# A change to a kernel

A Trainium2 kernel in raw Bass. Each change is traced through the code before it is run; then its result is given, and at the end why.

## The inputs

From the reference program:

~~~python
D_MODEL = 1024
BATCH = 1
SEQ = 1024
DEPTH = 1
RET_HEADS = 4
RET_DK = 64
RET_DV = 128
RET_QK = RET_HEADS * RET_DK
RET_V = RET_HEADS * RET_DV
CHUNK = 128
FOX_HEADS = 8
FOX_DH = 64
FOX_W = FOX_HEADS * FOX_DH
Q_BLOCK = 128
D_FF = -(-8 * D_MODEL // (3 * 256)) * 256
ROPE_BASE = 10000.0
EPS = 1e-6
IN_SIZES = (RET_QK, RET_QK, RET_V, RET_V, FOX_W, FOX_W, FOX_W, FOX_HEADS, D_MODEL, D_MODEL)
IN_COLS = sum(IN_SIZES)
ROPE_THETA = 10000.0
RMS_EPS = 1e-6
NEG_INF = -1e30
MLA_HEADS = 8
MLA_Q_RANK = 256
MLA_KV_RANK = 128
MLA_NOPE_DIM = 64
MLA_ROPE_DIM = 32
MLA_V_DIM = 64
MLA_QK_DIM = MLA_NOPE_DIM + MLA_ROPE_DIM
MLA_WIDTH = MLA_HEADS * MLA_V_DIM
DIL_CONFIGS = ((128, 1), (512, 4), (2048, 16))
DIL_GROUPS = len(DIL_CONFIGS)
DIL_HEADS_PER_GROUP = 8
DIL_HEAD_DIM = 64
DIL_HEADS = DIL_GROUPS * DIL_HEADS_PER_GROUP
DIL_QKV_WIDTH = DIL_HEADS * DIL_HEAD_DIM
DIL_WIDTH = DIL_HEADS_PER_GROUP * DIL_HEAD_DIM
IN_WIDTH = sum(IN_SPLITS)
def setup_inputs(seed=0):
    out = dict(first_inputs(seed))
    for name, value in second_inputs(seed + 1).items():
        if name != "x":
            out[name + "_2"] = value
    return out
def setup_inputs(seed=0):
    import zlib
    import numpy as np
    out = dict(_drawn_inputs(seed))
    spreads = {}
    factors = {'g_mix': 3.223,
     'g_ret_norm': 8.0,
     'g_fox_q': 8.0,
     'g_fox_k': 8.0,
     'g_ffn': 4.223,
     'attn_norm_g_2': 8.0,
     'b_gate_2': 22.437,
     'mla_q_norm_g_2': 8.0,
     'mla_kv_norm_g_2': 8.0,
     'final_norm_g_2': 2.669}
    for name, (base, spread) in spreads.items():
        noise = np.random.default_rng([zlib.crc32(name.encode()), seed]).standard_normal(out[name].shape)
        drawn = base * np.exp(spread * noise) if base else spread * noise
        out[name] = __import__('jax').numpy.asarray(drawn.astype(out[name].dtype))
    for name, factor in factors.items():
        out[name] = (out[name] * factor).astype(out[name].dtype)
    return out
~~~

## The kernel

This version passes the check below. Parts that the changes do not touch are left out, as marked.

~~~python
from contextlib import ExitStack
import numpy as np
import concourse.bass as bass
from concourse import mybir
F32 = mybir.dt.float32
F32R = mybir.dt.float32r
I32 = mybir.dt.int32
ACT = mybir.ActivationFunctionType
ALU = mybir.AluOpType
AX = mybir.AxisListType.X
P = 128
S = 1024
D = 1024
NT = S // P
KT = D // P
HALF = 512
D_FF = 2816
FT = D_FF // P
EPS = 1e-6
NEG = -1e30
RH = 4
MLA_SCALE = 96 ** -0.5
# ... lines 23 to 33 left out
def constants():
    c = np.zeros((P, N_CONST), np.float32)
    def put(name, a):
        at, n = CONST[name]
# ... lines 38 to 51 left out
    scale = np.empty((P, 2 * RH))
# ... lines 53 to 67 left out
def weight_units(w):
    units = []
    def unit(*blocks):
        a = np.concatenate(blocks, 1)
        units.append(np.pad(a, ((0, 0), (0, HALF - a.shape[1]))))
    def rows(a, k, c, n):
        return a[P * k:P * k + P, c:c + n]
    w1, w2 = w["w_in"][0], w["w_in_2"][0]
# ... lines 76 to 97 left out
    for c in range(FT):
        blocks = [rows(w[n][0], k, P * c, P) for n in ("w_gate", "w_up") for k in range(KT)]
        for b in range(0, 16, 4):
            unit(*blocks[b:b + 4])
    plain(w["w_down"][0], FT)
# ... lines 103 to 113 stand in the diff
    for h in range(8):
        blocks = [np.concatenate([rows(w2, k, C2[n] + 512 * g + 64 * h, 64) for n in ("q", "k")], 1)
                  for g in range(3) for k in range(KT)]
        blocks += [rows(w2, k, (C2["z_mla"] if h < 4 else C2["z_dil"]) + P * (h % 4), P) for k in range(KT)]
# ... lines 118 to 124 left out
class Line:
    def __init__(self, sem, steps, loops=False):
        self.sem, self.steps, self.per, self.loops, self.n = sem, steps, len(steps), loops, 0
        self.pos = {s: k + 1 for k, s in enumerate(steps)}
        assert len(self.pos) == self.per, "a step's name is not unique"
    def start(self, eng):
        if self.loops:
            eng.sem_inc(self.sem, self.per)
    def at(self, step, i=0):
        return i * self.per + (self.pos[step] + self.per if self.loops else self.pos[step])
    def did(self, ins, step):
        assert self.steps[self.n % self.per] == step, (step, self.steps[self.n % self.per])
        self.n += 1
        ins.then_inc(self.sem, 1)
    def wait(self, eng, step, i=0):
        eng.wait_ge(self.sem, self.at(step, i))
    def wait_before(self, eng, step, i=0):
        eng.wait_ge(self.sem, self.at(step, i) - self.per)
def flat(*parts):
    out = []
    for x in parts:
        out += [x] if isinstance(x, str) else list(x)
    return out
def build_two_blocks(nc, x, g_mix, b_forget, g_ret, g_fq, g_fk, g_ffn, pos, g_attn, b_gate,
                     g_mq, g_mkv, g_final, consts, stream, out, stop=None, dbg=None):
    root = ExitStack()
    with root:
        def sb(name, shape, dt=F32, scope=root):
            return scope.enter_context(nc.sbuf_tensor(name, shape, dt))
        def sem(name):
            return root.enter_context(nc.semaphore(name))
        def scratch(name, shape):
            return nc.dram_tensor(name, shape, F32, kind="Internal").ap()
# ... lines 158 to 163 left out
        ps = root.enter_context(nc.psum_tensor("ps", [P, 8, HALF], F32))
        raw = sb("raw", [P, 2, HALF])
        wh = sb("wh", [P, 2, HALF], F32R)
        wl = sb("wl", [P, 2, HALF], F32R)
# ... lines 168 to 171 left out
        identr = sb("identr", [P, P], F32R)
# ... lines 173 to 177 left out
        w_hi, w_split, begun = sem("w_hi"), sem("w_split"), sem("units_begun")
# ... lines 179 to 186 left out
        def use_unit(pe, u):
            pe.wait_ge(w_split, u + 3)
        def gemm_tokens(pe, units, n, u0, bank_free, line, steps, xh=hth, xl=htl, ready=None):
            last = units[-1][-1]
            for j, blocks in enumerate(units):
                use_unit(pe, u0 + j)
                for k, c in blocks:
# ... lines 194 to 196 left out
                    for t in range(NT):
                        if first:
                            bank_free(t)
                        for q, (a, b) in enumerate(((xh, wh), (xh, wl), (xl, wh))):
                            ins = nc.tensor.matmul(ps[:, t, 0:n], a[:, k, P * t:P * t + P], b[:, j % 2, c:c + n],
                                                   start=first and q == 0, stop=final and q == 2)
                            if (k, c) == blocks[0] and t == 0 and q == 0:
                                ins.then_inc(begun, 1)
                        if final:
                            line.did(ins, steps[t])
        def gemm_features(pe, blocks, u0, bank_free, line):
            for n, (ah, al, k, bank, first, step) in enumerate(blocks):
# ... lines 209 to 213 left out
                for half in range(2):
                    for q, (w, a) in enumerate(((wh, ah), (wl, ah), (wh, al))):
# ... lines 216 to 218 left out
                        if n % 4 == 0 and half == 0 and q == 0:
                            ins.then_inc(begun, 1)
                if step:
                    line.did(ins, step)
        def feature_step(pe, u, k, bank, line, step, halves=(0, 1)):
# ... lines 224 to 234 left out
        def feature_block(pe, u, bank, line, step, after=None):
# ... lines 236 to 239 left out
        class NormStage:
            def __init__(self, name, scope, gain, final=False, X=None, source=None):
# ... lines 242 to 252 left out
                lo = [[f"lo{t}.{h}" for h in range(2)] if not final else [] for t in range(NT)]
# ... lines 254 to 265 left out
            def act(self, act, tile_ready):
# ... lines 267 to 273 left out
                self.a.did(nc.scalar.activation(self.r[:, 0, :], self.ss[:, 0, :], ACT.Sqrt,
                                                scale=1.0 / D, bias=EPS), "sqrt")
# ... lines 276 to 325 left out
        class Retention:
            def __init__(self, scope):
# ... lines 328 to 367 left out
            def act(self, act):
# ... lines 369 to 399 left out
                a.did(nc.scalar.activation(self.stat[:, 1, :], self.stat[:, 0, :], ACT.Sqrt,
                                           scale=1.0 / 128, bias=EPS), "sqrt")
# ... lines 402 to 416 left out
            def dve(self, dve):
# ... lines 418 to 421 left out
                x1, x2 = z[:, :, :, 0, :], z[:, :, :, 1, :]
                T = [self.T[:, k, :].rearrange("p (t h n) -> p t h n", t=NT, h=8) for k in range(4)]
# ... lines 424 to 440 left out
                for c in range(NT):
# ... lines 442 to 445 left out
                    v.wait(dve, f"mask{c}")
                    v.did(nc.vector.tensor_tensor(self.sl[:], self.sf[:], self.sh[:], ALU.subtract), f"sl{c}")
                    if c < NT - 1:
# ... lines 449 to 456 left out
                        v.wait(dve, f"add{c}")
# ... lines 458 to 480 left out
            def pe(self, pe, u0):
# ... lines 482 to 484 left out
                gemm_tokens(pe, k8, HALF, u0 + 8, lambda t: a.wait(pe, f"z{t}"), p, [f"gv{t}" for t in range(NT)])
# ... lines 486 to 490 left out
                st = dict(h=self.sth, l=self.stl)
# ... lines 492 to 498 left out
                for c in range(NT):
# ... lines 500 to 505 left out
                    if c < NT - 1:
                        operands(c + 1)
                        if c:
                            v.wait(pe, f"add{c - 1}")
# ... lines 510 to 535 left out
        class KeyTile:
            def __init__(self, kt, at, mask=None):
                self.kt, self.at, self.mask = kt, at, mask
        class Unit:
# ... lines 540 to 546 stand in the diff
                N = self.N = self.HEADS * len(units)
                self.units = [units[n % 2] for n in range(N)]
                self.tiles = [(n, j) for n, u in enumerate(self.units) for j in range(len(u.tiles))]
                G = self.n_tiles = len(self.tiles)
                self.first = [self.tiles.index((n, 0)) for n in range(N)]
                self.last = [self.first[n] + len(u.tiles) - 1 for n, u in enumerate(self.units)]
                self.slots = range(start, G + 4)
# ... lines 554 to 563 stand in the diff
                        line += names
                    self.max_uses += self.max_guests(s)
                    for n, t in self.maxima_at(s):
                        steps_p.append(f"mx{n}.{t}")
# ... lines 568 to 580 left out
                self.a, self.v, self.p = (Line(sem(f"{name}_{e}"), x) for e, x in (("act", steps_a), ("dve", steps_v), ("pe", steps_p)))
                self.stored = sem(name + "_stored")
            def at(self, d, s):
                return [h for h in range(self.HEADS) if self.per * h + d == s]
# ... lines 585 to 593 left out
                return [n for n in range(self.N) if s == self.last[n]]
            def alloc(self, scope):
                n = self.name
                self.Vh = sb(n + "_vh", [P, NT, self.HEADS, 65], F32R, scope)
# ... lines 598 to 610 stand in the diff
                    self.max_first(pe)
                else:
                    line, _, step = self.max_uses[k - 1]
                    (self.a if line == "a" else self.v).wait(pe, step)
            def saved(self, eng):
                eng.wait_ge(self.stored, 64)
            def act(self, act):
# ... lines 618 to 630 stand in the diff
                        u = self.units[n]
                        p.wait(act, f"r{n}")
                        a.did(nc.scalar.activation(self.row(n // 2, slice(u.q0, u.q0 + HALF)), ps[0:1, self.MAX, :], ACT.Copy), f"row{n}")
                    for n in self.ended(s - 1):
                        p.wait(act, f"pv{self.last[n]}")
# ... lines 636 to 640 left out
                            v.wait(act, f"on{n}")
                            act.dma_start(heads_dram[self.branch][n // 4], self.OT[:]).then_inc(self.stored, 16)
            def dve(self, dve):
# ... lines 644 to 654 stand in the diff
                        p.wait(dve, "mx%d.%d" % due[-1])
                    for n, t in due:
                        keys, _ = self.units[n].maxima[t]
# ... lines 658 to 663 left out
                    for n in self.ended(s - 3):
# ... lines 665 to 668 left out
                        v.did(nc.vector.tensor_tensor(self.OT[64 * hh:64 * hh + 64, u.q0:u.q0 + HALF], self.OS[0:64, n % 2, :],
                                                      ps[0:64, self.OUT + n % 2, :], ALU.mult), f"on{n}")
            def pe(self, pe, u0):
# ... lines 672 to 683 stand in the diff
                        pairs = self.score_pairs(n // 2, slice(P * kt.kt, P * kt.kt + P), slice(u.q0 + kt.at, u.q0 + HALF))
# ... lines 685 to 691 stand in the diff
                        u, kt, h = self.units[n], self.units[n].tiles[j], n // 2
                        if j == 0:
                            if n >= 2:
                                v.wait(pe, f"on{n - 2}")
                            else:
# ... lines 697 to 703 stand in the diff
                        p.did(nc.tensor.matmul(ps[0:65, o, kt.at:HALF], self.Vh[:, kt.kt, h, :], lo, start=False, stop=final), f"pv{s}")
                    self.pe_prep(pe, s, u0)
                    for m, (n, t) in enumerate(self.maxima_at(s)):
                        u = self.units[n]
                        keys, mask = u.maxima[t]
# ... lines 709 to 735 left out
        class Fox(Streamed):
            MX_AT, ROW_AT, NEWTON = ((-7, -6, -5, -4), (-1, -1, -1, 0)), (-2, 4), 3
            V_BANKS = (0, 1, 6, 7)
            STEPS = (2, 0, 1, 2, 2, 2, 2, 1, 1, 1, 2)
            def __init__(self, scope):
                ts = range(NT)
                self.causal_t = sb("fox_causal_t", [P, P], F32R, scope)
                units = [self.unit(qb) for qb in (1, 0)]
                self.V_ORDER = (2, 3, 0, 1, 4, 5, 6, 7)
                def prep(s):
# ... lines 746 to 770 left out
                self.loaded, self.causal_set, self.fixed = sem("fox_loaded"), sem("fox_causal_set"), sem("fox_fixed")
            def unit(self, qb):
                tiles = [KeyTile(k, max(0, P * (k - 4 * qb)), self.causal_t[:] if k >= 4 * qb else None) for k in range(4 * qb + 4)]
                return Unit(0, HALF * qb, HALF, tiles, [(P * (4 * qb + t + 1), causal_r[:]) for t in range(4)])
# ... lines 775 to 781 left out
            def projected(self):
                return ps[:, self.PROJ:self.PROJ + 2, :].rearrange("p a b -> p (a b)")
            def v_pair(self, T, b):
                return T[:, 2 * b:2 * b + 2, 4:8, 0:64]
            def v_bank(self, b):
                return ps[:, self.V_BANKS[b], :].rearrange("p (t h d) -> p t h d", t=2, h=4)
# ... lines 788 to 795 left out
            def act_first(self, act):
                a, v, p = self.a, self.v, self.p
                act.dma_start(self.bf[:], b_forget[0].partition_broadcast(P)).then_inc(self.loaded, 16)
                for half, g in ((0, g_fq), (1, g_fk)):
                    act.dma_start(self.gcol[64 * half:64 * half + 64, :], g.rearrange("a p -> p a"), allow_slow_non_contiguous=True).then_inc(self.loaded, 16)
# ... lines 801 to 804 left out
                act.wait_ge(self.fixed, 8)
# ... lines 806 to 814 left out
            def act_prep(self, act, s):
                a, v, p = self.a, self.v, self.p
                copy = lambda out, x: nc.scalar.activation(out, x, ACT.Copy)
# ... lines 818 to 937 left out
            def project(self, pe, s, u0):
                a, v, p = self.a, self.v, self.p
                for h in range(self.HEADS):
                    o = s - (-9 if h == 1 else self.per * h - 24)
                    steps = (2,) * 8 if h == 1 else self.STEPS
                    if 0 <= o < len(steps):
                        for n in range(sum(steps[:o]), sum(steps[:o + 1])):
                            if n == 0:
                                if h:
                                    a.wait(pe, f"x.{h - 1}")
                                else:
                                    v.wait(pe, "vl3")
                            feature_step(pe, u0 + (12 + 2 * h if h else 8), n // 2, self.PROJ, p, f"g.{h}", (n % 2,))
# ... lines 951 to 1001 left out
            def __init__(self, name, scope, branches, bias):
                self.bias = bias
                self.br = branches
                self.OTh = sb(name + "_oth", [P, 8, S], F32R, scope)
                self.OTl = sb(name + "_otl", [P, 8, S], F32R, scope)
                self.M = sb(name + "_m", [P, KT, S], F32, scope)
                self.sg = sb(name + "_sg", [P, S], F32, scope)
                self.mm = sb(name + "_mm", [P, S], F32, scope)
                self.bg = sb(name + "_bg", [P, 16], F32, scope)
                self.a = Line(sem(name + "_act"), ["g0", "g1"], loops=True)
                self.v = Line(sem(name + "_dve"), ["m0", "m1", "sum"], loops=True)
                self.p = Line(sem(name + "_pe"), ["a0", "a1", "y0", "y1"], loops=True)
                self.ch, self.cl = sem(name + "_mh"), sem(name + "_ml")
                self.loaded = sem(name + "_loaded")
# ... lines 1016 to 1067 left out
            def __init__(self, scope, merge):
                self.m = merge
                self.R = sb("heads_raw", [P, 8, S], F32, scope)
                self.inn = [sem(f"heads_in{k}") for k in range(8)]
                self.hi, self.lo = sem("heads_hi"), sem("heads_lo")
# ... lines 1073 to 1086 left out
            def __init__(self, scope, merge):
                self.m = merge
                self.R = sb("gate_r", [P, 4, S], F32, scope)
                self.Z = sb("gate_z", [P, 4, S], F32, scope)
                self.inn = [sem(f"gate_in{q}") for q in range(4)]
                self.gated, self.hi, self.lo = sem("gate_gated"), sem("gate_hi"), sem("gate_lo")
# ... lines 1093 to 1114 left out
        class OutProjection:
            def __init__(self, name, norm, merge, source):
                self.norm, self.merge, self.source = norm, merge, source
                self.loaded, self.stored = sem(name + "_loaded"), sem(name + "_stored")
                self.v = Line(sem(name + "_dve"), [f"x{c}.{t}" for c in range(2) for t in range(NT)])
                self.p = Line(sem(name + "_pe"), [f"g{c}.{t}" for c in range(2) for t in range(NT)])
# ... lines 1121 to 1138 left out
        class FeedForward:
            def __init__(self, scope, norm):
                self.norm = norm
                self.FF = sb("ff", [P, FT, S], F32, scope)
                with ExitStack() as over:
                    self.g = sb("ff_gate", [P, 2, HALF * 2], F32, over)
                self.a = Line(sem("up_act"), ["s0", "s1"], loops=True)
                self.v = Line(sem("up_dve"), ["m0", "m1"], loops=True)
                self.p = Line(sem("up_pe"), ["g0", "u0", "g1", "u1"], loops=True)
# ... lines 1148 to 1173 left out
        class Down:
            def __init__(self, scope, ff, x_dram):
                self.ff, self.x_dram = ff, x_dram
                self.fh, self.fl = hth, htl
                self.X = sb("down_x", [P, NT, D], F32, scope)
                self.hi, self.lo, self.kdone = sem("down_hi"), sem("down_lo"), sem("down_kdone")
                self.full, self.added = sem("down_full"), sem("down_added")
                self.loaded, self.stored = sem("down_loaded"), sem("down_stored")
# ... lines 1182 to 1209 left out
            def pe(self, pe, u0):
                def step(i, s, c, first=False, final=False):
# ... lines 1212 to 1239 left out
        def rope(dve, line, i, prefix, x1, x2, cos, sin, t1, t2, loops=True):
# ... lines 1241 to 1251 left out
        class Latent:
            def __init__(self, scope, scope_ct):
# ... lines 1254 to 1265 left out
                self.a = Line(sem("lat_act"), flat("cos", "sin", [f"z{t}" for t in ts], "sq", "sqrt0", "sqrt1", ["th" + x for x in tr]))
                self.v = Line(sem("lat_dve"), flat(
                    "pf", "ang", "r0", "r1", "r2", "r3", "r4", "r5", "r6", "c0", "c1", "c2", "c3",
                    "s0", "s1", "rec", "n0", "n1", "g", "kcopy", rope_steps("k"), ["tl" + x for x in tr]))
                self.p = Line(sem("lat_pe"), flat([f"g{t}" for t in ts], ["tq" + x for x in tr]))
            def act(self, act):
                a, v, p = self.a, self.v, self.p
                act.dma_start(self.pi[:], pos.rearrange("a (t p) -> p (a t)", p=P), allow_slow_non_contiguous=True).then_inc(self.loaded, 16)
                act.dma_start(self.G[:, 0:256], g_mq[0].partition_broadcast(P)).then_inc(self.loaded, 16)
                act.dma_start(self.G[:, 256:384], g_mkv[0].partition_broadcast(P)).then_inc(self.loaded, 16)
# ... lines 1276 to 1290 left out
            def dve(self, dve):
                a, v, p = self.a, self.v, self.p
                ts, tt = nc.vector.tensor_scalar, nc.vector.tensor_tensor
                W = self.w
                dve.wait_ge(self.loaded, 48)
                def chain(ins, step):
                    v.did(ins, step)
                    v.wait(dve, step)
# ... lines 1299 to 1336 left out
            def pe(self, pe, u0):
# ... lines 1338 to 1340 left out
                v.wait(pe, "g")
                for w in range(3):
                    for h in range(2):
                        for t in range(4):
# ... lines 1345 to 1366 stand in the diff
            def score_pairs(self, h, keys, cols):
                b = h % 2
                return ((self.Kh[0:97, b, keys], self.Qh[0:97, b, cols]), (self.Kl[0:96, b, keys], self.Qh[0:96, b, cols]),
# ... lines 1370 to 1379 stand in the diff
                return ps[:, self.v_bank(j, b), :].rearrange("p (t h d) -> p t h d", t=2, h=4)
# ... lines 1381 to 1413 stand in the diff
                    ts(st1[:, :, 64 + 16 * q:80 + 16 * q], rope2[:, 0, :, 32:48], 1.0, None, ALU.mult).then_inc(self.staged, 1)
                for q, f in enumerate((-1.0, 1.0)):
# ... lines 1416 to 1509 stand in the diff
        class Dilated:
            HEADS, SLOTS, RING, LEAD = 8, 10, (2, 3, 0), 2
            PAIRS0 = ((0, 7), (1, 2), (3, 4), (5, 6))
            def __init__(self, scope):
# ... lines 1514 to 1549 left out
                self.a = Line(sem("dil_act"), flat(
# ... lines 1551 to 1554 left out
                self.v = Line(sem("dil_dve"), flat(
# ... lines 1556 to 1558 left out
                self.p = Line(sem("dil_pe"), flat(
# ... lines 1560 to 1565 left out
                self.masks_in, self.masks, self.fixed = sem("dil_masks_in"), sem("dil_masks"), sem("dil_fixed")
# ... lines 1567 to 1594 left out
            def pieces(self, g, tile, at):
                if g == 0:
                    q0, q1 = max(P * tile - 64, 0), min(P * tile + 192, S)
# ... lines 1598 to 1632 left out
            def projected(self, g):
                return ps[:, self.bank(g):self.bank(g) + 2, :].rearrange("p a b -> p (a b)")
# ... lines 1635 to 1755 left out
            def dve(self, dve):
# ... lines 1757 to 1780 left out
                def second(s, g):
# ... lines 1782 to 1784 left out
                    X = self.rotated(s, g)
# ... lines 1786 to 1789 left out
                def low(s, g):
                    a.wait(dve, f"qh{s}.{g}")
                    v.wait(dve, f"add{s}.{g}")
                    R = self.rotated(s, g)
                    v.did(tt(self.G[64:128, g, :], R[0:64, :], self.G[0:64, g, :], ALU.subtract), f"ql{s}.{g}")
                    a.wait(dve, f"kh{s}.{g}")
                    v.did(tt(self.F[0:64, g, :], R[64:128, :], self.F[64:128, g, :], ALU.subtract), f"kl{s}.{g}")
# ... lines 1797 to 1857 left out
            def pe(self, pe, u0):
# ... lines 1859 to 1863 left out
                for b in range(4):
                    T = (self.OS if b < 2 else self.OT)[:].rearrange("p (t n) -> p t n", t=NT)
# ... lines 1866 to 2030 left out
        at = 0
# ... lines 2032 to 2167 left out
def kernel(**inputs):
# ... lines 2169 to 2177 left out
    for name, a in given.items():
        arrays[f"in_{name}_dram"] = a
        args.append(nc.dram_tensor(f"in_{name}_dram", a.shape, _mybir.dt.from_np(a.dtype), kind="ExternalInput").ap())
# ... lines 2181 to 2184 left out
~~~

## The check

Each version is built for the chip and then run in the instruction-level simulator with its race detector on. The run must end, and the outputs must be finite and agree with the reference within bounds. A version can fail by a data race, a semaphore race, a deadlock, NaN or inf, wrong values, a read of memory that it has not written, or a refusal by the build. The simulator fills memory that was never written with NaN and refuses most reads of bytes that still belong to an earlier tile.

## Change 1, to the kernel above

~~~diff
--- before.py
+++ after.py
@@ -103,11 +103,11 @@
     for k in range(KT):
         unit(rows(w2, k, C2["lat"], LAT))
     uq, ukv = w["w_uq_2"][0], w["w_ukv_2"][0]
-    for j in range(2):
-        unit(*[rows(ukv, 0, 128 * h + 64, 64) for h in range(4 * j, 4 * j + 4)])
     for h in range(8):
         c = 96 * h
         unit(*[np.concatenate([rows(uq, k, c, 96), rows(uq, k, c + 80, 16), rows(uq, k, c + 64, 16)], 1) for k in range(2)], rows(ukv, 0, 128 * h, 64))
+        for j in range(2 if h == 0 else 0):
+            unit(*[rows(ukv, 0, 128 * i + 64, 64) for i in range(4 * j, 4 * j + 4)])
     for pair in range(4):
         for k in range(KT):
             unit(*[rows(w2, k, C2["v"] + 512 * g + P * pair, P) for g in range(3)])
@@ -540,7 +540,7 @@
             def __init__(self, hh, q0, width, tiles, maxima):
                 self.hh, self.q0, self.width, self.tiles, self.maxima = hh, q0, width, tiles, maxima
         class Streamed:
-            HEADS, PROJ, MAX, OUT = 8, 2, 4, 6
+            HEADS, PROJ, MAX, OUT, LEAD, RING = 8, 2, 4, 6, 1, 2
             def __init__(self, name, branch, units, start, scale, first, prep):
                 self.name, self.branch, self.of_head, self.scale = name, branch, units, scale
                 self.per = sum(len(u.tiles) for u in units)
@@ -554,10 +554,11 @@
                 steps_a, steps_v, steps_p = (list(x) for x in first)
                 self.max_uses = []
                 for s in self.slots:
-                    if 0 <= s + 1 < G:
-                        steps_p.append(f"st{s + 1}")
-                        steps_a += [f"hi{s + 1}", f"p{s + 1}"]
-                        steps_v.append(f"lo{s + 1}")
+                    g = s + self.LEAD
+                    if 0 <= g < G:
+                        steps_p.append(f"st{g}")
+                        steps_a += [f"hi{g}", f"p{g}"]
+                        steps_v.append(f"lo{g}")
                     if 0 <= s < G:
                         steps_p.append(f"pv{s}")
                     for line, names in zip((steps_a, steps_v, steps_p), prep(s)):
@@ -598,13 +599,13 @@
                 self.Vl = sb(n + "_vl", [P, NT, self.HEADS, 64], F32R, scope)
                 self.nm = sb(n + "_nm", [P, self.N, 4], F32R, scope)
                 self.rinv = sb(n + "_rinv", [P, 2, 4], F32, scope)
-                self.PTh = sb(n + "_pth", [P, 2, HALF], F32R, scope)
-                self.PTl = sb(n + "_ptl", [P, 2, HALF], F32R, scope)
+                self.PTh = sb(n + "_pth", [P, self.RING, HALF], F32R, scope)
+                self.PTl = sb(n + "_ptl", [P, self.RING, HALF], F32R, scope)
                 self.OS = sb(n + "_os", [P, 2, HALF], F32, scope)
                 self.OT = sb(n + "_ot", [P, S], F32, scope)
             def scores(self, g):
                 n, j = self.tiles[g]
-                return ps[:, g % 2, self.units[n].tiles[j].at:HALF]
+                return ps[:, g % self.RING, self.units[n].tiles[j].at:HALF]
             def max_free(self, pe, what):
                 k = [use[1] for use in self.max_uses].index(what)
                 if not k:
@@ -618,13 +619,13 @@
                 a, v, p, G = self.a, self.v, self.p, self.n_tiles
                 self.act_first(act)
                 for s in self.slots:
-                    g = s + 1
+                    g = s + self.LEAD
                     if 0 <= g < G:
                         at = self.units[self.tiles[g][0]].tiles[self.tiles[g][1]].at
                         p.wait(act, f"st{g}")
-                        if g >= 2:
-                            p.wait(act, f"pv{g - 2}")
-                        a.did(nc.scalar.activation(self.PTh[:, g % 2, at:HALF], self.scores(g), ACT.Exp, scale=self.scale), f"hi{g}")
+                        if g >= self.RING:
+                            p.wait(act, f"pv{g - self.RING}")
+                        a.did(nc.scalar.activation(self.PTh[:, g % self.RING, at:HALF], self.scores(g), ACT.Exp, scale=self.scale), f"hi{g}")
                         a.did(nc.scalar.activation(self.scores(g), self.scores(g), ACT.Exp, scale=self.scale), f"p{g}")
                     self.act_prep(act, s)
                     for n in self.rows_at(s):
@@ -644,11 +645,11 @@
                 a, v, p, G = self.a, self.v, self.p, self.n_tiles
                 self.dve_first(dve)
                 for s in self.slots:
-                    g = s + 1
+                    g = s + self.LEAD
                     if 0 <= g < G:
                         at = self.units[self.tiles[g][0]].tiles[self.tiles[g][1]].at
                         a.wait(dve, f"p{g}")
-                        v.did(nc.vector.tensor_tensor(self.PTl[:, g % 2, at:HALF], self.scores(g), self.PTh[:, g % 2, at:HALF], ALU.subtract), f"lo{g}")
+                        v.did(nc.vector.tensor_tensor(self.PTl[:, g % self.RING, at:HALF], self.scores(g), self.PTh[:, g % self.RING, at:HALF], ALU.subtract), f"lo{g}")
                     self.dve_prep(dve, s)
                     due = self.maxima_at(s)
                     if due:
@@ -672,12 +673,12 @@
                 a, v, p, G = self.a, self.v, self.p, self.n_tiles
                 self.pe_first(pe, u0)
                 for s in self.slots:
-                    g = s + 1
+                    g = s + self.LEAD
                     if 0 <= g < G:
                         n, j = self.tiles[g]
                         u, kt = self.units[n], self.units[n].tiles[j]
-                        if g >= 2:
-                            v.wait(pe, f"lo{g - 2}")
+                        if g >= self.RING:
+                            v.wait(pe, f"lo{g - self.RING}")
                         if j == 0:
                             a.wait(pe, f"row{n}")
                             self.scores_first(pe, n)
@@ -685,7 +686,7 @@
                         for q, (m, r) in enumerate(pairs):
                             ins = nc.tensor.matmul(self.scores(g), m, r, start=q == 0, stop=q == len(pairs) - 1)
                         if kt.mask is not None:
-                            ins = nc.tensor.matmul(ps[:, g % 2, kt.at:kt.at + P], identr[:], kt.mask, start=False, stop=True, skip_group_check=True)
+                            ins = nc.tensor.matmul(ps[:, g % self.RING, kt.at:kt.at + P], identr[:], kt.mask, start=False, stop=True, skip_group_check=True)
                         p.did(ins, f"st{g}")
                     if 0 <= s < G:
                         n, j = self.tiles[s]
@@ -697,7 +698,7 @@
                                 self.out_first(pe, n)
                         v.wait(pe, f"lo{s}")
                         final = j == len(u.tiles) - 1
-                        hi, lo = self.PTh[:, s % 2, kt.at:HALF], self.PTl[:, s % 2, kt.at:HALF]
+                        hi, lo = self.PTh[:, s % self.RING, kt.at:HALF], self.PTl[:, s % self.RING, kt.at:HALF]
                         o = self.OUT + n % 2
                         nc.tensor.matmul(ps[0:65, o, kt.at:HALF], self.Vh[:, kt.kt, h, :], hi, start=j == 0, stop=False)
                         nc.tensor.matmul(ps[0:64, o, kt.at:HALF], self.Vl[:, kt.kt, h, :], hi, start=False, stop=False)
@@ -1345,22 +1346,23 @@
                             ins = nc.tensor.transpose(ps[:, 2 * w + h, P * t:P * t + P], self.J[:, 4 * h + t, P * w:P * w + P], ident[:])
                         p.did(ins, f"tq{w}.{h}")
         class Latents(Streamed):
-            MX_AT, ROW_AT = ((-7, -6, -5, -4), (0, 1, 2, 3)), (-2, 5)
+            LEAD, RING, PROJ = 2, 3, 3
+            MX_AT, ROW_AT = ((-7, -6, -5, -4), (1, 2, 3, 4)), (-3, 5)
             def __init__(self, scope, lat):
                 self.lat = lat
                 units = [Unit(0, HALF * qb, HALF, [KeyTile(k, 0) for k in range(NT)], [(S, None)] * 4) for qb in range(2)]
                 def prep(s):
-                    at = lambda step, d: [f"{step}.{h}" for h in self.at(d, s)]
-                    return (flat(at("qn", -12), at("qp", -10), at("kh", -8)),
-                            flat(at("t1", -12), at("t2", -12), at("x", -11), at("ql0", -11), at("ql1", -10), at("kl", -8)),
-                            flat(at("q", -13), at("k", -9)))
-                w = [f"{j}.{b}" for j in range(2) for b in range(4)]
-                super().__init__("mla", 2, units, -16, MLA_SCALE,
-                                 (flat(["w" + x for x in w], "tb", "kp0", "kp1"), flat(["wl" + x for x in w], "kq0", "kq1"), ["v0", "v1", "tt", "tk"]), prep)
+                    at = lambda d, *steps: [f"{step}.{h}" for h in self.at(d, s) for step in steps]
+                    four = lambda slot, step: [f"{step}.{b}" for b in range(4)] if s == slot else []
+                    return (flat(four(-18, "w0"), at(-17, "qn0", "qp0"), at(-11, "qn1"), at(-9, "qp1", "kh0"), at(-8, "kh1"), four(-6, "w1")),
+                            flat(at(-19, "ta0", "tb0"), four(-18, "wl0"), at(-18, "x0"), at(-17, "ql0"), at(-16, "qm0"),
+                                 at(-11, "ta1", "tb1"), at(-10, "x1", "ql1"), at(-9, "qm1", "kl0"), at(-8, "kl1"), four(-6, "wl1")),
+                            flat(at(-20, "q0"), ["tt", "tk"] if s == -20 else [], ["v0"] if s == -19 else [], at(-16, "q1"), at(-9, "k0"), at(-8, "k1"), ["v1"] if s == -7 else []))
+                super().__init__("mla", 2, units, -20, MLA_SCALE, (["tb", "kp0", "kp1"], ["kq0", "kq1"], []), prep)
                 self.alloc(scope)
                 f = lambda name: sb("mla_" + name, [P, 2, S], F32R, scope)
                 self.Qh, self.Ql, self.Kh, self.Kl = f("qh"), f("ql"), f("kh"), f("kl")
-                self.TB, self.T = sb("mla_tb", [P, S], F32, scope), sb("mla_t", [P, S], F32, scope)
+                self.TB, self.T = sb("mla_tb", [P, S], F32, scope), sb("mla_t", [P, HALF], F32, scope)
                 self.fixed, self.staged = sem("mla_fixed"), sem("mla_staged")
             def row(self, h, cols):
                 return self.Qh[96:97, h % 2, cols]
@@ -1370,10 +1372,8 @@
                         (self.Kh[0:96, b, keys], self.Ql[0:96, b, cols]))
             def max_pair(self, h, q, k):
                 return self.Qh[0:96, h % 2, q], self.Kh[0:96, h % 2, k]
-            def projected(self, a, b):
-                return ps[a:b, self.PROJ:self.PROJ + 2, :].rearrange("p a b -> p (a b)")
             def v_bank(self, j, b):
-                return (4, 5, 6, 7)[b] if j == 0 else (2, 3, 0, 1)[b]
+                return (0, 1, 2, 6 + j)[b]
             def v_pair(self, T, j, b):
                 return T[:, 2 * b:2 * b + 2, 4 * j:4 * j + 4, 0:64]
             def v_made(self, j, b):
@@ -1381,33 +1381,44 @@
             def act_first(self, act):
                 a, v, p = self.a, self.v, self.p
                 act.wait_ge(self.fixed, 2)
-                for j in range(2):
-                    p.wait(act, f"v{j}")
-                    for b in range(4):
-                        a.did(nc.scalar.activation(self.v_pair(self.Vh, j, b), self.v_made(j, b), ACT.Copy), f"w{j}.{b}")
                 p.wait(act, "tk")
                 a.did(nc.scalar.activation(self.TB[64:128, :], ps[64:128, 4:6, :].rearrange("p a b -> p (a b)"), ACT.Copy), "tb")
                 for b in range(2):
                     a.did(nc.scalar.activation(self.Kh[64:96, b, :], ps[64:96, 6:8, :].rearrange("p a b -> p (a b)"), ACT.Copy), f"kp{b}")
             def act_prep(self, act, s):
                 a, v, p = self.a, self.v, self.p
-                for h in self.at(-12, s):
-                    p.wait(act, f"q.{h}")
+                copy = lambda out, x: nc.scalar.activation(out, x, ACT.Copy)
+                cols = (slice(0, HALF), slice(HALF, S))
+                if s == -18:
+                    p.wait(act, "v0")
+                    for b in range(4):
+                        a.did(copy(self.v_pair(self.Vh, 0, b), self.v_made(0, b)), f"w0.{b}")
+                for h in self.at(-17, s):
+                    p.wait(act, f"q0.{h}")
                     if h >= 2:
                         p.wait(act, f"st{self.per * h - 17}")
-                    a.did(nc.scalar.activation(self.Qh[0:64, h % 2, :], self.projected(0, 64), ACT.Copy), f"qn.{h}")
-                for h in self.at(-10, s):
-                    v.wait(act, f"x.{h}")
-                    a.did(nc.scalar.activation(self.Qh[64:96, h % 2, :], self.T[64:96, :], ACT.Copy), f"qp.{h}")
+                    a.did(copy(self.Qh[0:64, h % 2, cols[0]], ps[0:64, self.PROJ, :]), f"qn0.{h}")
+                    v.wait(act, f"x0.{h}")
+                    a.did(copy(self.Qh[64:96, h % 2, cols[0]], self.T[64:96, :]), f"qp0.{h}")
+                for h in self.at(-11, s):
+                    p.wait(act, f"q1.{h}")
+                    a.did(copy(self.Qh[0:64, h % 2, cols[1]], ps[0:64, self.PROJ, :]), f"qn1.{h}")
+                for h in self.at(-9, s):
+                    v.wait(act, f"x1.{h}")
+                    a.did(copy(self.Qh[64:96, h % 2, cols[1]], self.T[64:96, :]), f"qp1.{h}")
+                    p.wait(act, f"k0.{h}")
+                    a.did(copy(self.Kh[0:64, h % 2, cols[0]], ps[0:64, self.PROJ, :]), f"kh0.{h}")
                 for h in self.at(-8, s):
-                    p.wait(act, f"k.{h}")
-                    a.did(nc.scalar.activation(self.Kh[0:64, h % 2, :], self.projected(0, 64), ACT.Copy), f"kh.{h}")
+                    p.wait(act, f"k1.{h}")
+                    a.did(copy(self.Kh[0:64, h % 2, cols[1]], ps[0:64, self.PROJ, :]), f"kh1.{h}")
+                if s == -6:
+                    p.wait(act, "v1")
+                    for b in range(4):
+                        a.did(copy(self.v_pair(self.Vh, 1, b), self.v_made(1, b)), f"w1.{b}")
             def dve_first(self, dve):
                 a, v, p = self.a, self.v, self.p
                 tt, ts = nc.vector.tensor_tensor, nc.vector.tensor_scalar
                 st1, st2 = self.OS[:].rearrange("p a b -> p (a b)").rearrange("p (t n) -> p t n", t=NT), self.OT[:].rearrange("p (t n) -> p t n", t=NT)
-                nc.vector.memset(self.Kh[96:97, :, :].bitcast(F32), 1.0).then_inc(self.fixed, 1)
-                nc.vector.memset(self.Vh[:, :, :, 64].bitcast(F32), 1.0).then_inc(self.fixed, 1)
                 nc.vector.memset(st1[:, :, 0:64], 0.0).then_inc(self.staged, 1)
                 nc.vector.memset(st2, 0.0).then_inc(self.staged, 1)
                 for q in range(2):
@@ -1416,94 +1427,133 @@
                     ts(st1[:, :, 96 + 16 * q:112 + 16 * q], rope2[:, 1, :, 32:48], f, None, ALU.mult).then_inc(self.staged, 1)
                 dve.wait_ge(self.staged, 6)
                 nc.vector.tensor_copy(st2[:, :, 64:96], kpe[:]).then_inc(self.staged, 1)
-                for j in range(2):
-                    for b in range(4):
-                        a.wait(dve, f"w{j}.{b}")
-                        v.did(tt(self.v_pair(self.Vl, j, b), self.v_made(j, b), self.v_pair(self.Vh, j, b), ALU.subtract), f"wl{j}.{b}")
+                nc.vector.memset(self.Kh[96:97, :, :].bitcast(F32), 1.0).then_inc(self.fixed, 1)
+                nc.vector.memset(self.Vh[:, :, :, 64].bitcast(F32), 1.0).then_inc(self.fixed, 1)
                 a.wait(dve, "kp1")
                 for b in range(2):
                     v.did(tt(self.Kl[64:96, b, :], ps[64:96, 6:8, :].rearrange("p a b -> p (a b)"), self.Kh[64:96, b, :], ALU.subtract), f"kq{b}")
             def dve_prep(self, dve, s):
                 a, v, p = self.a, self.v, self.p
                 tt = nc.vector.tensor_tensor
-                for h in self.at(-12, s):
-                    b = h % 2
-                    p.wait(dve, f"q.{h}")
-                    if h >= 2:
-                        p.wait(dve, f"st{self.per * h - 17}")
-                    v.did(tt(self.projected(64, 96), self.projected(64, 96), self.TB[64:96, :], ALU.mult), f"t1.{h}")
-                    v.did(tt(self.T[64:96, :], self.projected(96, 128), self.TB[96:128, :], ALU.mult), f"t2.{h}")
+                cols = (slice(0, HALF), slice(HALF, S))
+                nope, pe_, rot, T = ps[0:64, self.PROJ, :], ps[64:96, self.PROJ, :], ps[96:128, self.PROJ, :], self.T[64:96, :]
+                def products(h, n):
+                    p.wait(dve, f"q{n}.{h}")
+                    if n == 0:
+                        a.wait(dve, "tb")
+                    if n or h:
+                        v.wait(dve, f"qm0.{h}" if n else f"qm1.{h - 1}")
+                    v.did(tt(pe_, pe_, self.TB[64:96, cols[n]], ALU.mult), f"ta{n}.{h}")
+                    v.did(tt(T, rot, self.TB[96:128, cols[n]], ALU.mult), f"tb{n}.{h}")
+                def total(h, n):
+                    v.wait(dve, f"tb{n}.{h}")
+                    v.did(tt(T, pe_, T, ALU.add), f"x{n}.{h}")
+                def low(h, n):
+                    a.wait(dve, f"qn{n}.{h}")
+                    v.did(tt(self.Ql[0:64, h % 2, cols[n]], nope, self.Qh[0:64, h % 2, cols[n]], ALU.subtract), f"ql{n}.{h}")
+                def low_rotated(h, n):
+                    a.wait(dve, f"qp{n}.{h}")
+                    v.did(tt(self.Ql[64:96, h % 2, cols[n]], T, self.Qh[64:96, h % 2, cols[n]], ALU.subtract), f"qm{n}.{h}")
+                def low_keys(h, n):
+                    a.wait(dve, f"kh{n}.{h}")
+                    v.did(tt(self.Kl[0:64, h % 2, cols[n]], nope, self.Kh[0:64, h % 2, cols[n]], ALU.subtract), f"kl{n}.{h}")
+                def values(j):
+                    for b in range(4):
+                        a.wait(dve, f"w{j}.{b}")
+                        v.did(tt(self.v_pair(self.Vl, j, b), self.v_made(j, b), self.v_pair(self.Vh, j, b), ALU.subtract), f"wl{j}.{b}")
+                for h in self.at(-19, s):
+                    products(h, 0)
+                if s == -18:
+                    values(0)
+                for h in self.at(-18, s):
+                    total(h, 0)
+                for h in self.at(-17, s):
+                    low(h, 0)
+                for h in self.at(-16, s):
+                    low_rotated(h, 0)
                 for h in self.at(-11, s):
-                    b = h % 2
-                    v.wait(dve, f"t2.{h}")
-                    v.did(tt(self.T[64:96, :], self.projected(64, 96), self.T[64:96, :], ALU.add), f"x.{h}")
-                    a.wait(dve, f"qn.{h}")
-                    v.did(tt(self.Ql[0:64, b, :], self.projected(0, 64), self.Qh[0:64, b, :], ALU.subtract), f"ql0.{h}")
+                    products(h, 1)
                 for h in self.at(-10, s):
-                    b = h % 2
-                    a.wait(dve, f"qp.{h}")
-                    v.did(tt(self.Ql[64:96, b, :], self.T[64:96, :], self.Qh[64:96, b, :], ALU.subtract), f"ql1.{h}")
+                    total(h, 1)
+                    low(h, 1)
+                for h in self.at(-9, s):
+                    low_rotated(h, 1)
+                    low_keys(h, 0)
                 for h in self.at(-8, s):
-                    a.wait(dve, f"kh.{h}")
-                    v.did(tt(self.Kl[0:64, h % 2, :], self.projected(0, 64), self.Kh[0:64, h % 2, :], ALU.subtract), f"kl.{h}")
+                    low_keys(h, 1)
+                if s == -6:
+                    values(1)
             def pe_first(self, pe, u0):
-                a, v, p = self.a, self.v, self.p
+                pass
+            def unit_of(self, h):
+                return h + 2 if h else 0
+            def project(self, u, begins, c, width, ks, half):
                 C = dict(h=self.lat.CTh, l=self.lat.CTl)
                 W = dict(h=wh, l=wl)
-                for j in range(2):
-                    use_unit(pe, u0 + j)
-                    for t in range(NT):
-                        for q, (m, r) in enumerate((("h", "h"), ("h", "l"), ("l", "h"))):
-                            ins = nc.tensor.matmul(ps[:, self.v_bank(j, t // 2), 256 * (t % 2):256 * (t % 2) + 256], C[m][:, 2, P * t:P * t + P], W[r][:, j, 0:256],
-                                                   start=q == 0 and t % 2 == 0, stop=q == 2, skip_group_check=True)
-                            if t == 0 and q == 0:
-                                ins.then_inc(begun, 1)
-                    p.did(ins, f"v{j}")
+                for k in ks:
+                    for q, (m, r) in enumerate((("h", "h"), ("l", "h"), ("h", "l"))):
+                        ins = nc.tensor.matmul(ps[0:width, self.PROJ, :], W[m][:, u % 2, c + P * (k % 2):c + P * (k % 2) + width],
+                                               C[r][:, k, HALF * half:HALF * half + HALF], start=k == ks[0] and q == 0, stop=k == ks[-1] and q == 2)
+                        if begins and k == ks[0] and q == 0:
+                            ins.then_inc(begun, 1)
+                return ins
+            def tables(self, pe):
                 pe.wait_ge(self.staged, 7)
-                v.wait(pe, "wl0.3")
                 for T, bank, step in ((self.OS[:].rearrange("p a b -> p (a b)"), 4, "tt"), (self.OT[:], 6, "tk")):
                     for t in range(NT):
                         ins = nc.tensor.transpose(ps[:, bank + t // 4, P * (t % 4):P * (t % 4) + P], T[:, P * t:P * t + P], ident[:])
-                    p.did(ins, step)
-                pe.wait_ge(self.fixed, 2)
-            def project(self, u, c, width, halves):
+                    self.p.did(ins, step)
+            def values(self, pe, u0, j):
                 C = dict(h=self.lat.CTh, l=self.lat.CTl)
                 W = dict(h=wh, l=wl)
-                for k, half in halves:
-                    for q, (m, r) in enumerate((("h", "h"), ("l", "h"), ("h", "l"))):
-                        ins = nc.tensor.matmul(ps[0:width, self.PROJ + half, :], W[m][:, u % 2, c + P * (k % 2):c + P * (k % 2) + width],
-                                               C[r][:, k, HALF * half:HALF * half + HALF], start=k != 1 and q == 0, stop=k != 0 and q == 2)
-                        if k == 0 and half == 0 and q == 0:
+                use_unit(pe, u0 + 1 + j)
+                for t in range(NT):
+                    if t == 6 and j == 0:
+                        self.v.wait(pe, "kq1")
+                    elif t == 0 and j == 1:
+                        self.v.wait(pe, "wl0.3")
+                    for q, (m, r) in enumerate((("h", "h"), ("h", "l"), ("l", "h"))):
+                        ins = nc.tensor.matmul(ps[:, self.v_bank(j, t // 2), 256 * (t % 2):256 * (t % 2) + 256], C[m][:, 2, P * t:P * t + P], W[r][:, (1 + j) % 2, 0:256],
+                                               start=q == 0 and t % 2 == 0, stop=q == 2, skip_group_check=True)
+                        if t == 0 and q == 0 and j == 1:
                             ins.then_inc(begun, 1)
-                return ins
+                self.p.did(ins, f"v{j}")
             def pe_prep(self, pe, s, u0):
                 a, v, p = self.a, self.v, self.p
-                for n, d in enumerate((-16, -15, -14, -13)):
-                    for h in self.at(d, s):
-                        if n == 0:
-                            v.wait(pe, f"kl.{h - 1}" if h else "wl1.1")
-                            use_unit(pe, u0 + 2 + h)
-                        ins = self.project(h, 0, P, ((n // 2, n % 2),))
-                        if n == 3:
-                            p.did(ins, f"q.{h}")
-                for n, d in enumerate((-10, -9)):
-                    for h in self.at(d, s):
-                        if n == 0:
-                            v.wait(pe, f"ql0.{h}")
-                        ins = self.project(h, 2 * P, 64, ((2, n),))
-                        if n == 1:
-                            p.did(ins, f"k.{h}")
+                for h in self.at(-20, s):
+                    if h:
+                        v.wait(pe, f"kl1.{h - 1}")
+                    use_unit(pe, u0 + self.unit_of(h))
+                    p.did(self.project(self.unit_of(h), True, 0, P, (0, 1), 0), f"q0.{h}")
+                if s == -20:
+                    self.tables(pe)
+                if s == -19:
+                    self.values(pe, u0, 0)
+                for h in self.at(-16, s):
+                    v.wait(pe, f"ql0.{h}")
+                    p.did(self.project(self.unit_of(h), False, 0, P, (0, 1), 1), f"q1.{h}")
+                for h in self.at(-9, s):
+                    v.wait(pe, f"ql1.{h}")
+                    p.did(self.project(self.unit_of(h), False, 2 * P, 64, (2,), 0), f"k0.{h}")
+                for h in self.at(-8, s):
+                    v.wait(pe, f"kl0.{h}")
+                    p.did(self.project(self.unit_of(h), False, 2 * P, 64, (2,), 1), f"k1.{h}")
+                    if h == 0:
+                        p.wait(pe, "k1.0")
+                        pe.sem_inc(begun, 1)
+                if s == -7:
+                    self.values(pe, u0, 1)
             def max_first(self, pe):
                 self.a.wait(pe, "tb")
             def max_operands(self, pe, h):
-                self.a.wait(pe, f"kh.{h}")
+                self.a.wait(pe, f"kh1.{h}")
             def scores_first(self, pe, n):
                 if n == 0:
                     self.v.wait(pe, "wl1.3")
                 if n % 2 == 0:
-                    self.v.wait(pe, f"kl.{n // 2}")
+                    self.v.wait(pe, f"kl1.{n // 2}")
             def out_first(self, pe, n):
-                self.v.wait(pe, "kq1")
+                self.v.wait(pe, "wl1.3")
         class Slot:
             def __init__(self, g, tiles, c0, c1, mask):
                 self.g, self.tiles, self.c0, self.c1, self.mask = g, tiles, c0, c1, mask
~~~

### Trace

1. Hunks in order.
- `weight_units`: the stream becomes head 0, V0, V1, heads 1 to 7.
- `Streamed`: `LEAD`, `RING` default to 1 and 2; step lists, `PTh`/`PTl`, `scores`, act, dve and pe use them.
- `Latents`: `LEAD, RING, PROJ = 2, 3, 3`, new `MX_AT`, `ROW_AT`, start -20, new steps, `T` is [P, 512].
- `projected` removed; `v_bank` is (0, 1, 2, 6+j).
- `act_first`, `act_prep`, `dve_first`, `dve_prep`: work per half in bank 3; V copies at slots -18 and -6; two `fixed` memsets moved.
- `pe_first` emptied; `tables`, `values`, `project`, `pe_prep` rewritten; `begun` increments moved; `out_first` waits `wl1.3`.

2. Fox keeps 1 and 2, so its code is unchanged. For Latents, per = 16, G = 128; banks: scores 0 to 2, projection 3, maxima from 4, out 6 and 7. `at(d, s)` puts head h at slot 16h + d. The step lists match the emission order on all three engines: PE q0, tt, tk, v0, q1, k0, k1, v1; ACT and DVE in their printed order.

3. Weight stream. Units: u0 head 0 (slot 0), u0+1 V0 (slot 1), u0+2 V1 (slot 0), u0+2+h head h. `unit_of(h) % 2` and `(1 + j) % 2` agree with that. `begun` rises at q0.0, after `p.wait(pe, "k1.0")`, at V1's first matmul, then at q0.h: ten increments for ten units. The increment for u0+1 frees slot 0 only after k1.0 completes. V1's increment frees slot 1, last read by V0 at slot -19. q0.1 at slot -4 follows V1 at -7. The splitter's lines are left out.

4. Bank 3, head h. q0 waits `kl1.{h-1}`, which follows kh1. q1 waits `ql0`, issued after x0, which waited `tb0`. k0 waits `ql1`, k1 waits `kl0`. Every reader is done before each overwrite.

5. Can ACT and DVE collide in bank 3? The Trainium skill's page "PSUM — Partial Sum Buffer" says two engines collide per bank and 32-partition quadrant, reads included. ACT reads partitions 0:64; ta, tb and x touch 64:128. `ql` and `kl` read 0:64 only after waiting on qn and kh. No shared quadrant is left unordered.

6. `T`. `products` waits `qm0.h` or `qm1.{h-1}`, and each qm waited on ACT's qp read of `T`. `total` waits `tb{n}`, and the count covers ta too. `products(h, 0)` now waits `a "tb"` before reading `TB`. Both hazards are closed.

7. Overwrite of Q and K buffers by head h, last used by head h-2, whose final score is `st{16h-17}`. With LEAD 2 PE issues it at slot 16h-19. qn0.h waits it at 16h-17. `ql0` waits qn0, `qm0` waits qp0, and the later copies follow on ACT. For h = 2: st15 issues at slot 13, q0.2 at 12, qn0.2 at 15. The guard holds and points backward in slots.

8. V banks. tt writes 4 and 5, tk writes 6 and 7. V0 writes 0, 1, 2, then bank 6 at t = 6 after `kq1`, which waited `kp1`. V1 waits `wl0.3` before banks 0 to 2; bank 7's readers kp and kq are covered by the earlier `kq1` wait. st0 at slot -2 waits `wl1.3` in `scores_first`, and `out_first` does the same for banks 6 and 7.

9. Start of the stage for cycles. DVE stages, PE does q0.0, waits staged 7, tt, tk; ACT waits fixed 2, tk, writes tb, kp; DVE kq; PE V0. `fixed` is raised before `a.wait(dve, "kp1")`, so no cycle forms.

10. The removed `pe.wait_ge(self.fixed, 2)`. PE reads `Kh[96:97]` and `Vh[..., 64]` later. ACT waits fixed 2 before tb and kp1; DVE's kq waits kp1; PE waits `kq1`. The order survives through that chain. The removed `v.wait(pe, "wl0.3")` guarded V banks 4 to 7, which V0 no longer fills before the tables.

11. `OS` and `OT` staging is read by tt and tk; later writes come after pv steps that PE completes later. Bank 3 at q0.0 carries no wait, as the first matmuls of the stage carried none before; the stage boundary is left out.

12. Ring. At slot s PE issues st(s+2), waiting `lo{s-1}`, then pv(s), waiting `lo{s}`. hi(g) waits `pv{g-3}`, issued at slot g-3, while ACT is at g-2. lo(g) writes `PTl[g % 3]` after p(g), hence after pv(g-3). Trips: g = 0 bank 0, g = 3 bank 0 waits lo0, g = 127 bank 1 waits lo124. `range(start, G + 4)` covers all.

13. Rows. `maxima_at`, `rows_at` and `max_uses` are left out. Read as offsets from 16h, row of unit 2h falls at 16h-3 and its first score issues at 16h-2; unit 2h+1 has its row at 16h+5 and first score g = 16h+8 at slot 16h+6. Both keep the one-slot gap of the old values (-2 against -1). Maxima at 16h-7 wait `kh1.h`, done at 16h-8; kh1 follows qp1 on ACT, so Qh is complete.

14. Cross-waits in the prep slots, head 1. Slot -4 q0.1 waits kl1.0 (slot -8). DVE slot -3 products, -2 x0, ACT -1 qn0 and qp0, DVE -1 ql0, 0 qm0; PE slot 0 q1.1 waits ql0.1. In slot -1 ACT runs hi1 first, needing st1, issued by PE at slot -1 before any prep. At slot 16h-9: DVE ql1 came at -10; PE k0; ACT qp1, kh0; DVE qm1, kl0; PE at -8 first st and pv, needing lo of g up to s, which DVE issues ahead of prep. DVE at slot -9 does lo(s+2), needing p(s+2), which ACT issues before kh0. Each wait resolves within its slot or earlier.

15. V1 at slot -7: PE runs `pe_prep` before the maxima; ACT w1 at -6 waits `v1`; DVE wl1 at -6 precedes its maxima reads. PE's mx at -6 may wait DVE's use from -7, which precedes wl1. `use_unit(u0+2)` depends on the increment given at slot -8. No loop closes.

16. Space and operands. `PTh` and `PTl` grow by 4096 bytes together, `T` shrinks by 2048: net 2 KiB per partition; the total cannot be formed. Each DVE instruction has one PSUM input, except ta, whose output is PSUM with one PSUM input. Matmul outputs are 512 wide; `start` at k = ks[0] opens each group alone in bank 3.

17. No fault was found in the printed lines. The riskiest new access is V1's weights landing in slot 0 while head 0's k1 still reads it, closed by `p.wait(pe, "k1.0")` before `pe.sem_inc(begun, 1)`; next is V0 into bank 6, closed by the `kq1` wait. Residual risk lies in the unattached `begun` increment, the moved maxima schedule and the 2 KiB of growth. The version is expected to pass.

Verdict before the run: it passes the check (chance of passing: 66 in 100).

### Result

The version passed the check. It also gave the right result on a Trainium2 chip.

## Why change 1 passed

A near version failed with a data race:

~~~text
RaceCondition: Single-core race (core 0)
WRITE(mla_t) without proper synchronization with prior op READ(mla_t) which is DVE instruction #718, but this WRITE is only synchronized with DVE instructions through #717.
Prior Instruction I-4576 : DVE TensorTensor wait:S[mla_act]>=9 out=[dt.float32r@mla_ql_set+131072:[[2048, 32], [1, 512]]] in=[dt.float32@mla_t_set+32768:[[512, 32], [1, 512]], dt.float32r@mla_qh_set+131072:[[2048, 32], [1, 512]]] op=AluOpType.subtract  update:S[mla_dve]++1
[cut]
~~~

From that version to this one:

~~~diff
--- before.py
+++ after.py
@@ -1442,4 +1442,6 @@
                     if n == 0:
                         a.wait(dve, "tb")
+                    if n or h:
+                        v.wait(dve, f"qm0.{h}" if n else f"qm1.{h - 1}")
                     v.did(tt(pe_, pe_, self.TB[64:96, cols[n]], ALU.mult), f"ta{n}.{h}")
                     v.did(tt(T, rot, self.TB[96:128, cols[n]], ALU.mult), f"tb{n}.{h}")
~~~

The weak place was `T`, cut to `[P, HALF]` and now filled anew for each half of a head. The rule comes from the message: a write needs proper synchronization with the earlier read, by a wait or an explicit drain, even when both run on DVE.

The prior instruction I-4576 is `qm0.0`. It waits `mla_act>=9`, and ACT's steps count tb 1, kp 2 and 3, w0 4 to 7, qn0.0 8, qp0.0 9. It reads `mla_t` at 32768 = 64 × 512. The write is not printed; it is likely `tb1.0`. In the near version that write waited only on `q1.0`, which PE issues after `v.wait(pe, f"ql0.{h}")`. That chain ends at `ql0.0`, one DVE step before `qm0.0`, which matches #717 against #718.

The line `v.wait(dve, f"qm0.{h}" if n else f"qm1.{h - 1}")` closes the gap. Its n = 0 branch is also covered by `q0.h` waiting on `kl1.{h - 1}`, which follows `qm1.{h - 1}`. Before the change, `t2.h` was protected the same way: `q.h` waited on `kl.{h - 1}`, issued after the reader `ql1.{h - 1}`.

The Trainium skill's page "VectorE: DVE Perf Modes" measures stale same-engine reads after writes; on write after read it does not say. The near version on a chip: not run.

The trace in hindsight. Step 6 decided it by quoting the `qm` wait on `T`, though step 17 ranked the V1 weights and bank 6 as riskier. Step 16 is false twice. "Each DVE instruction has one PSUM input, except ta": ta has exactly one, while qm has none, since `T` and `Qh` are both SBUF. "Matmul outputs are 512 wide": those in `values` are 256 wide. Step 13 is false in "Both keep the one-slot gap of the old values": by its own reading, the row of unit 2h+1 stayed at 16h+5 while its first score moved from slot 16h+7 to 16h+6, so that gap shrank from two slots to one. Steps 3, 11, 13 and 15 rested on left-out lines (splitter, stage boundary, `maxima_at`, `rows_at`, `max_uses`). The pass settles the 2 KiB growth, the moved maxima schedule and the `pe.sem_inc(begun, 1)` doubt for the check.

To carry over. When a scratch buffer is halved and rewritten within one head, find its last reader and check that the next write's wait chain reaches that step's count, also when reader and writer share an engine. A chain through another engine may end one step short.
